# A change to a kernel

A Trainium2 kernel in raw Bass. Each change is traced through the code before it is run; then its result is given, and at the end why.

## The inputs

From the reference program:

~~~python
D_MODEL = 1024
BATCH = 1
SEQ = 256
DEPTH = 2
DEC_BATCH = 8
DEC_SEQ = 4
PAST_LEN = 256
PAGE_SIZE = 128
HEAD_DIM = 64
H_A = 8
H_B = 8
MIX_W_EVEN = (H_A + H_B) * HEAD_DIM
DIL_PATTERNS = ((128, 1), (512, 4), (2048, 16))
WINDOW_MAX = 2048
DIL_Q_BLOCK = 64
SB_Q_BLOCK = 128
SB_BIAS_INIT = -6.0
H_C = 4
DK_C = 128
DV_C = 128
H_D = 16
P_D = 64
N_D = 64
G_D = 4
D_INNER_D = H_D * P_D
CONV_W = 4
CONV_DIM = D_INNER_D + 2 * G_D * N_D
MIX_W_ODD = H_C * DV_C + D_INNER_D
IN_W_ODD = 2 * H_C * DK_C + 2 * H_C * DV_C + D_INNER_D + CONV_DIM + H_D
CHUNK = 64
D_FF = 2816
N_EXPERTS = 8
TOP_K = 2
D_FF_E = 3584
N_EVEN = (DEPTH + 1) // 2
N_ODD = DEPTH // 2
EPS = 1e-6
kernel_name = 'hybrid_dilated_stickbreak_hgrn2_mamba2_step'
~~~

The reference program's inputs, by name, type and shape:

~~~text
x_prompt: float32 [1, 256, 1024]
x_sample: float32 [8, 4, 1024]
cache_win_k: float32 [8, 1, 256, 8, 64]
cache_win_v: float32 [8, 1, 256, 8, 64]
cache_sb_k: float32 [20, 1, 128, 8, 64]
cache_sb_v: float32 [20, 1, 128, 8, 64]
page_table: int32 [8, 2]
state_hgrn: float32 [8, 1, 4, 128, 128]
state_ssm: float32 [8, 1, 16, 64, 64]
state_conv: float32 [8, 1, 3, 1536]
norm_mix_even: float32 [1, 1024]
w_in_even: float32 [1, 1024, 3072]
w_out_even: float32 [1, 1024, 1024]
sb_bias: float32 [1, 8]
norm_ffn_even: float32 [1, 1024]
w1_ffn: float32 [1, 1024, 2816]
w3_ffn: float32 [1, 1024, 2816]
w2_ffn: float32 [1, 2816, 1024]
norm_mix_odd: float32 [1, 1024]
w_in_odd: float32 [1, 1024, 4624]
hgrn_lb_logits: float32 [2, 512]
hgrn_gain: float32 [1, 512]
conv_w: float32 [1, 4, 1536]
conv_b: float32 [1, 1536]
dt_bias: float32 [1, 16]
a_log: float32 [1, 16]
d_skip: float32 [1, 16]
ssm_gain: float32 [1, 1024]
w_out_odd: float32 [1, 1536, 1024]
norm_ffn_odd: float32 [1, 1024]
w_router: float32 [1, 1024, 8]
we1: float32 [1, 8, 1024, 3584]
we3: float32 [1, 8, 1024, 3584]
we2: float32 [1, 8, 3584, 1024]
norm_final: float32 [1024]
~~~

## The kernel

This version passes the check below. Parts that the changes do not touch are left out, as marked.

~~~python
from contextlib import ExitStack
import concourse.bass as bass
import numpy as np
from concourse import mybir
F32 = mybir.dt.float32
F32R = mybir.dt.float32r
I32 = mybir.dt.int32
ALU = mybir.AluOpType
ACT = mybir.ActivationFunctionType
AX = mybir.AxisListType.X
P = 128
D = 1024
DC = D // P
# ... lines 14 to 16 left out
T = TP + TS
# ... lines 18 to 26 left out
HM = 16
# ... lines 28 to 34 left out
EARLY_SLOTS = 3
CAP = 96
GROUP = 32
MAX_ITEMS = NE + 2 * T // (CAP + 1)
ITEMS = MAX_ITEMS + 1
GROUPS = 3 * ITEMS
# ... lines 41 to 46 stand in the diff
VEC = {"norm_mix_even": 0, "norm_ffn_even": 8, "norm_mix_odd": 16, "norm_ffn_odd": 24, "norm_final": 32,
       "hgrn_lb_logits": 40, "hgrn_gain": 48, "ssm_gain": 52, "conv_w": 60, "conv_b": 108}
NVEC = 120
CC = 12
WARM = 5
def shape_constants():
# ... lines 53 to 61 left out
    edge = GROUP * np.arange(GROUPS + 1)
    c["group_edge"] = np.tile(np.concatenate([edge - FAR, edge + 1]), (P, 1))
    within = p % GROUP - GROUP
# ... lines 65 to 68 left out
    c["quarter"] = p[:, None] // GROUP * 1.0
    c["quarter_less"] = c["quarter"] - 1
    c["unused_row"] = 4.0 * (2 * T + GROUP * (np.arange(GROUPS) % 3)[None, :] + (p % GROUP)[:, None]) + c["quarter"]
# ... lines 72 to 76 left out
    for h in range(HM):
# ... lines 78 to 124 left out
    at, out = 0, {}
# ... lines 126 to 129 left out
class Count:
    def __init__(self, sem):
        self.sem, self.total, self.base = sem, 0, 0
    def up(self, by=1):
        self.total += by
        return self.sem, by
    def at(self, n):
        assert self.base + n > 0
        return self.sem, self.base + n
    def all(self):
        return self.sem, self.total
class Kernel:
    def __init__(self, nc, ctx, ins, outs, core, attn):
        self.nc, self.ins, self.outs = nc, ins, outs
        self.ctx = ctx
        self.counts = {}
        self.core_at, self.core_n = columns(core)
        self.attn_at, self.attn_n = columns(attn)
        self.ps = ctx.enter_context(nc.psum_tensor("ps", [P, 8, 512], F32))
        self.residual = self.sb(ctx, "residual", [P, DC, T])
        self.act = self.sb(ctx, "act", [P, DC, T])
        self.core = self.sb(ctx, "core", [P, self.core_n])
        self.vec = self.sb(ctx, "vec", [P, NVEC])
        self.ones_wide = self.sb(ctx, "ones_wide", [P, T])
        self.blocks = self.weight_blocks()
# ... lines 155 to 160 stand in the diff
        return self.counts[name]
    def stage(self, **how):
        for c in self.counts.values():
            c.base = c.total
        return self.nc.Block(**how)
# ... lines 166 to 168 left out
    def table(self, name):
        a, b = self.attn_at[name]
        return self.attn[:, a:b]
    def weight_blocks(self):
        i = self.ins
        cols = lambda w, a, n: (w[0].rearrange("(k p) n -> p k n", p=P)[:, :, a:a + n], "cols", n)
        rows = lambda w, a, n: (w[0].rearrange("(k p) n -> p k n", p=P)[:, a:a + n, :], "rows", n)
# ... lines 176 to 179 left out
        blocks += [rows(i["w2_ffn"], 4 * n, min(4, FC - 4 * n)) for n in range(-(-FC // 4))]
        blocks += [cols(i["w_in_odd"], WCOLS * n, min(WCOLS, 4624 - WCOLS * n)) for n in IN_ODD_BLOCKS]
        blocks += [rows(i["w_out_odd"], 4 * n, 4) for n in range(3)]
        return blocks
    def slot(self, n, how, width):
        flat = self.ring[:, n % EARLY_SLOTS, :]
        if how == "cols":
            return flat[:, 0:DC * width].rearrange("p (k n) -> p k n", k=DC)
        if how == "rows":
            return flat[:, 0:width * D].rearrange("p (k n) -> p k n", k=width)
        return flat.rearrange("p (k w n) -> p k w n", k=DC, w=2)
    def stream(self, sp, upto):
        for n in range(self.issued, min(upto, len(self.blocks))):
# ... lines 193 to 203 left out
            self.landed[n] = loaded.sem, loaded.total
# ... lines 205 to 207 left out
def stage_load(k, bias, bias8, pages):
    nc, ins = k.nc, k.ins
    START = k.core_at["ones"][1]
    assert k.core_at["ident"] == (0, P) and START == 2 * P
    with ExitStack() as s:
        tok = k.sb(s, "tok", [P, 3, D])
        rows = k.sb(s, "rows", [P, P])
# ... lines 215 to 217 left out
        with k.stage() as block:
            @block.sync
            def _(sp):
                sp.dma_start(k.core[:, 0:START], ins["core_tables"][:, 0:START]).then_inc(*const_in.up(16))
                sp.dma_start(tok[:, 0:2, :], ins["x_prompt"][0].rearrange("(t p) d -> p t d", p=P)).then_inc(*x_in.up(16))
                sp.dma_start(tok[0:TS, 2, :], ins["x_sample"].rearrange("b t d -> (b t) d")).then_inc(*x_in.up(16))
# ... lines 224 to 230 left out
            def _(act):
                act.dma_start(rows[0:NVEC, :], ins["vectors"]).then_inc(*vec_in.up(16))
# ... lines 233 to 237 left out
            def _(pe):
# ... lines 239 to 244 left out
                for c in range(DC):
# ... lines 246 to 249 left out
                    for i, (a, n) in enumerate(TILES):
                        mm = pe.transpose(k.ps[:, 1 + c % 4, a:a + n], tok[0:n, i, P * c:P * c + P], ident[0:n, 0:n])
                    mm.then_inc(*turned.up())
                pe.wait_ge(*vec_in.at(16))
                pe.transpose(k.ps[:, 5, 0:NVEC], rows[0:NVEC, :], ident[0:NVEC, 0:NVEC]).then_inc(*turned.up())
# ... lines 255 to 264 left out
class Squares:
    def __init__(self, k):
        self.k, self.squared = k, k.count("squared")
# ... lines 268 to 275 left out
class Norm:
    def __init__(self, k, s, gain, parts=None):
        self.k, self.gain, self.parts = k, gain, parts
        self.rstd = k.sb(s, f"rstd_{gain}", [P, T])
        self.mean, self.root = k.count("mean"), k.count("root")
        self.normed, self.rounded, self.rest = k.count("normed"), k.count("x_rounded"), k.count("x_rest")
# ... lines 282 to 295 left out
    def apply(self, dve):
# ... lines 297 to 300 left out
        dve.tensor_scalar(self.rstd[:, :], k.ps[:, 0, 0:T], 1.0 / D, EPS, ALU.mult, ALU.add).then_inc(*self.mean.up())
# ... lines 302 to 314 left out
class Joined:
    def __init__(self, *bufs):
        self.bufs = list(bufs)
    def __getitem__(self, at):
        p, c, cols = at
        for buf in self.bufs:
            n = buf.shape[1]
            first = c.start if isinstance(c, slice) else c
            if first < n:
                return buf[p, c, cols]
            c = slice(c.start - n, c.stop - n) if isinstance(c, slice) else c - n
class SplitInput:
    def __init__(self, k, x, chunks, parts):
        self.x, self.parts, self.chunks, self.made = x, [Joined(p) for p in parts], chunks, 0
        self.rounded, self.rest = k.count("x_rounded"), k.count("x_rest")
    def round_pair(self, act, n):
        act.copy(self.parts[0][:, 2 * n:2 * n + 2, :], self.x[:, 2 * n:2 * n + 2, :]).then_inc(*self.rounded.up())
    def take_pair(self, dve, n):
        at = slice(2 * n, 2 * n + 2)
# ... lines 334 to 339 left out
class GroupNorm:
    def __init__(self, k, x, rs):
        self.k, self.x, self.rs = k, x, rs
        self.rooted, self.scaled = k.count("root"), k.count("out")
# ... lines 344 to 351 left out
class Split:
    def __init__(self, k, s, tag, halves, used, pieces=False):
        self.k, self.halves, self.used, self.pieces = k, halves, used, pieces
        self.hi = [k.sb(s, f"w_hi{n}{tag}", [P, SLOT // 2], F32R) for n in range(2)]
        self.lo = [k.sb(s, f"w_lo{n}{tag}", [P, SLOT // 2], F32R) for n in range(2)]
        self.hi_done, self.lo_done = k.count("hi_done"), k.count("lo_done")
# ... lines 358 to 367 left out
    def round_pieces(self, act, c):
        for h in range(2):
            n, first, raw, (a, _) = self.halves[h]
            at = slice(c * a // DC, (c + 1) * a // DC)
            if first and c == 0:
                act.wait_ge(*self.k.arrived(n))
            act.copy(self.view(self.hi, h)[:, at, :], raw[:, at, :]).then_inc(*self.hi_done.up())
# ... lines 375 to 390 left out
    def tile(self, out, h, j):
        cols = slice(P * j, P * j + P)
        return out, lambda c: self.view(self.hi, h)[:, c, cols], lambda c: self.view(self.lo, h)[:, c, cols]
    def round_hi(self, act, h):
        if h >= len(self.halves):
            return
        n, first, raw, _ = self.halves[h]
# ... lines 398 to 401 left out
        act.copy(self.view(self.hi, h), raw).then_inc(*self.hi_done.up())
# ... lines 403 to 408 left out
    def products(self, pe, out, h, cols, rows, x, first, last, source=None):
        hi, lo = self.view(self.hi, h), self.view(self.lo, h)
        for c, r in enumerate(rows):
# ... lines 412 to 416 left out
        for c, r in enumerate(rows):
            mm = pe.matmul(out, lo[:, c, cols], x[0][:, r, :], start=False, stop=last and c == len(rows) - 1)
        return mm
def gemm(k, tag, first, widths, x, copy_out, by_vector=False, upto=None, load_more=None, gain=None):
# ... lines 421 to 424 left out
    with ExitStack() as s:
# ... lines 426 to 430 left out
        with k.stage() as block:
# ... lines 432 to 438 left out
            def _(pe):
                if norm:
                    sp_.start_products(pe, norm, x, [[sp_.tile(k.ps[:, 2 * h + j, 0:T], h, j) for j in range(2)] for h in range(2)], [[done] * 2] * 2)
                for m in range(4 if norm else 0, chunks):
# ... lines 443 to 447 left out
                    sp_.products(pe, k.ps[:, m % 8, 0:T], h, slice(P * (m % 2), P * (m % 2) + P), range(DC), x, True, True,
# ... lines 449 to 470 left out
            def _(dve):
# ... lines 472 to 476 left out
                    for n in range(DC // 2):
                        source.take_pair(dve, n)
                for h in range(len(halves)):
                    sp_.take_lo(dve, h + 1)
                    for m in range(2 * h + (not by_vector), 2 * h + 2):
# ... lines 482 to 489 stand in the diff
        self.lg = flat[:, 2 * D + 64:2 * D + 88].rearrange("p (i e) -> p i e", i=3)
        self.chosen = flat[:, 2 * D + 88:2 * D + 112].rearrange("p (i e) -> p i e", i=3)
        self.sums = flat[:, 2 * D + 112:2 * D + 118].rearrange("p (u i) -> p u i", u=2)
        self.gt, self.eq = (work[:, 192 * n:192 * n + 192].rearrange("p (i e f) -> p i e f", i=3, e=NE) for n in range(2))
        self.junk = work[:, 512:1024]
        self.gain, self.gains_in = k.const("head_pair"), k.count("x_in")
        at = k.core_at["ssd_past"][0]
        self.last_gain = k.core[:, at:at + D]
        self.wr_in, self.weighted, self.scored, self.turned, self.added, self.step = (k.count(n) for n in (
            "router_in", "normed", "scored", "turned", "residual_added", "dve_step"))
    def turned_at(self, i, u):
        return self.k.ps[0:TILES[i][1], 1 + 3 * u + i, :]
    def load(self, sp):
        k = self.k
# ... lines 504 to 509 stand in the diff
        dve.memset(self.sums, 0.0).then_inc(*self.step.up())
        dve.memset(self.lg, 0.0).then_inc(*self.step.up())
        dve.wait_ge(*self.wr_in.at(16))
        dve.tensor_tensor(self.wr, self.wr, gain, ALU.mult).then_inc(*self.weighted.up())
    def score(self, pe, c):
# ... lines 515 to 556 left out
    def take(self, act):
        act.wait_ge(*self.step.at(1))
        act.wait_ge(*self.turned.at(1))
        act.copy(self.rows[0][:, 0:512], self.turned_at(0, 0))
        act.copy(self.rows[1][:, 0:512], self.turned_at(1, 0))
# ... lines 562 to 587 left out
def gemm_rows(k, tag, first, total, x, source=None, norm=None, head=None):
    half_done, added = k.count("row_half_done"), k.count("residual_added")
    nblocks = -(-total // 4)
    halves = [(first + n, j == 0, k.slot(first + n, "rows", min(4, total - 4 * n))[:, 2 * j:2 * j + 2, :], (2, D))
              for n in range(nblocks) for j in range(min(4, total - 4 * n) // 2)]
    last = len(halves) - 1
    with ExitStack() as s:
# ... lines 595 to 600 left out
        with k.stage() as block:
            sp_.start()
            @block.sync
            def _(sp):
                k.stream(sp, first + nblocks + EARLY_SLOTS)
                if head:
                    head.load(sp)
            @block.tensor
            def _(pe):
                for h in range(len(halves)):
                    pe.wait_ge(*sp_.hi_done.at(h + 1))
                    for m in range(DC):
                        mm = sp_.products(pe, k.ps[:, m, 0:T], h, slice(P * m, P * m + P), range(2 * h, 2 * h + 2), x,
# ... lines 614 to 616 left out
                        if head and h == last:
                            head.follow(pe, m)
                if not head:
                    squares.sums(pe)
            @block.scalar
            def _(act):
# ... lines 623 to 633 left out
                if head:
                    head.take(act)
# ... lines 636 to 640 left out
            def _(dve):
# ... lines 642 to 648 left out
                if head:
                    head.weigh(dve)
# ... lines 651 to 654 left out
                if head:
                    head.choose(dve)
# ... lines 657 to 675 left out
def stage_attention(k, qkv, v_tokens, k_tokens, keys, bias, bias8, pages):
# ... lines 677 to 679 left out
    W_S = PAST + TS
    with ExitStack() as s:
# ... lines 682 to 712 left out
        with k.stage() as block:
# ... lines 714 to 753 left out
            def _(pe):
# ... lines 755 to 802 left out
                def turn_keys(u, b):
                    if u >= UNITS:
                        return
                    pe.wait_ge(keys_in[b].sem, keys_by[u])
# ... lines 807 to 834 left out
                def mix_s(u):
                    pe.wait_ge(vals_in.sem, vals_by[u])
# ... lines 837 to 852 left out
                pe.matmul(k.ps[:, 7, 0:1], k.table("row_head")[0:8, :], bias8[:, :], start=True, stop=True).then_inc(*biased.up())
# ... lines 854 to 881 left out
            def _(dve):
# ... lines 883 to 889 left out
                def logits(i):
# ... lines 891 to 893 left out
                    if m == 0:
                        raw = k.ps[:, 0:2, :].rearrange("p a (b n) -> p (a b) n", b=2)[:, :, 0:W]
# ... lines 896 to 952 left out
                def logits_s(u):
                    dve.wait_ge(*scored_s.at(u + 1))
                    raw = k.ps[:, 7, 0:W_S]
# ... lines 956 to 958 left out
                    else:
                        dve.scalar_tensor_tensor(zs[:, :], raw, SCALE, part("stick_off_s", u), ALU.mult, ALU.add).then_inc(*z_ready_s.up())
# ... lines 961 to 973 left out
                def mask_s(u):
                    dve.wait_ge(*mixed_s.at(u + 1))
                    dve.tensor_tensor(own[:, :].rearrange("p (h d) -> p h d", h=8), k.ps[:, 7, :].rearrange("p (h d) -> p h d", h=8),
                                      k.table("own_head").unsqueeze(2).broadcast_to([P, 8, HD]), ALU.mult).then_inc(*masked_s.up())
# ... lines 978 to 1000 left out
                dve.tensor_scalar(k.table("stick_off_s"), k.table("stick_off_s"), stats[:, 3:4], None, ALU.add).then_inc(*dve_step.up())
# ... lines 1002 to 1028 left out
            def _(act):
# ... lines 1030 to 1041 left out
                def take_scores(i):
# ... lines 1043 to 1045 left out
                    W = P * (t + 1)
                    act.wait_ge(*scored.at(i + 1))
                    act.wait_ge(*weighed.at(i - 1))
                    for j in range(4):
                        h = 4 * g + 2 * (j % 2) + j // 2
                        raw = k.ps[:, j // 2, 256 * (j % 2):256 * (j % 2) + W]
# ... lines 1052 to 1054 left out
                    act.sem_inc(taken.sem, 1)
                    taken.up()
                def exps(i):
# ... lines 1058 to 1060 left out
                    W = P * (t + 1)
# ... lines 1062 to 1076 left out
                def stick(i):
                    if i < N_STEPS and steps[i][0] == 1:
                        W = P * (steps[i][1] + 1)
# ... lines 1080 to 1213 left out
def stage_in_odd(k, x, proj, conv_in, conv_in_s, dt, xc, hg, dta, par):
# ... lines 1215 to 1230 left out
    acum, wend = dta["acum"], dta["wend"]
# ... lines 1232 to 1236 left out
    with ExitStack() as s:
# ... lines 1238 to 1242 left out
        with k.stage() as block:
# ... lines 1244 to 1251 left out
            def _(sp):
# ... lines 1253 to 1256 left out
                sp.dma_start(dta["rows_dram"].ap(), acum[:, 0:TP]).then_inc(*k.count("vals_in").up(16))
                sp.dma_start(dta["rows_s_dram"].ap(), acum[:, TP:T]).then_inc(*k.count("vals_in").up(16))
# ... lines 1259 to 1296 left out
            def _(act):
# ... lines 1298 to 1303 left out
                def silu(c):
                    act.wait_ge(*tapped.at(c + 1))
                    act.activation(xc[:, c, :], xc[:, c, :], ACT.Silu).then_inc(*silued.up())
                def extra(g):
# ... lines 1308 to 1312 left out
                    if g == 6:
                        await_chunks(act, range(X, DT))
                        act.wait_ge(*placed.at(CC))
# ... lines 1316 to 1330 left out
                    if g == 12:
                        act.wait_ge(*diffed.at(2))
                        act.activation(wend[:, :], wend[:, :], ACT.Exp).then_inc(*ended.up())
# ... lines 1334 to 1351 left out
            def _(dve):
# ... lines 1353 to 1355 left out
                def conv(c0):
                    for j in range(1, 4):
                        for c in (c0, c0 + 1):
                            if j == 1:
                                dve.wait_ge(*first_tap.at(2 * c + 2))
                            else:
                                dve.wait_ge(dve_step.sem, dve_step.total - (1 if j == 3 and c > c0 else 2))
# ... lines 1363 to 1415 left out
                dve.tensor_copy(conv_in_s[:, :, :, 0:3],
                                k.ps[:, 7, 0:24 * CC].rearrange("p (c b r) -> p c b r", c=CC, r=3)).then_inc(*past.up())
# ... lines 1418 to 1778 left out
def load_rows(k, sp, dta, n):
    landed = k.count(f"keys_in{n % 2}")
    rows = dta["rows_dram"].ap()[4 * n:4 * n + 4, :].unsqueeze(0).broadcast_to([P, 4, TP])
    sp.dma_start(dta["rows"][:, n % 2, :, :], rows).then_inc(*landed.up(16))
    dta["rows_in"].append(landed.all())
def stage_ssd(k, proj, xc, dta, mixed_out, source):
    dtt, at_s, rows, rows_s, ebc = (dta[x] for x in ("tok", "tok_s", "rows", "rows_s", "ebc"))
    first_out = 4
    dve_step = k.count("dve_step")
    with ExitStack() as s:
# ... lines 1789 to 1826 left out
        with k.stage() as block:
# ... lines 1828 to 1840 left out
            def _(pe):
# ... lines 1842 to 1894 left out
                for i in range(2):
                    for c in range(2):
                        mm = pe.transpose(k.ps[:, 2, 256 * i + P * c:256 * i + P * c + P], xc[:, 8 + c, P * i:P * i + P], ident)
# ... lines 1898 to 1900 left out
                for q in range(4):
                    for J in range(2):
                        r = half(q // 2)
                        mm = pe.matmul(k.ps[quarter(q), 3 + q // 2, TS * J:TS * J + TS], xc[r, 8 + J, TP:T], xc[r, 10 + J, TP:T], start=True, stop=True,
# ... lines 1905 to 1955 left out
            def _(dve):
# ... lines 1957 to 1966 left out
                def take(j):
                    y = mixed_out[:, first_out + j, 0:TP]
                    dve.wait_ge(*n_["y_dot"].at(j + 1))
                    then(dve.scalar_tensor_tensor(y, xc[:, j, 0:TP], dta["skip"][:, j:j + 1], k.ps[:, 5 + j % 2, 0:TP], ALU.mult, ALU.add), n_["y_taken"])
                    dve.tensor_tensor(y, y, proj[:, Z + j, 0:TP], ALU.mult).then_inc(*n_["scaled"].up())
# ... lines 1972 to 2002 left out
                for par in range(2):
                    r, step = half(par), 2 * TS + NT
                    dve.tensor_copy(c_own[r, :, TS * par:TS * par + NB * step].rearrange("p g (b z) -> p g b z", b=NB)[:, :, :, 0:NT],
                                    xc[r, 10:12, TP:T].rearrange("p g (b t) -> p g b t", t=NT)).then_inc(*n_["placed"].up())
# ... lines 2007 to 2017 left out
                wend = at_s[:, 2, :, :].rearrange("p J u -> p (J u)").unsqueeze(2).broadcast_to([P, 4, 64])
                dve.wait_ge(*n_["inter_tok"].at(1))
                for i in range(2):
                    w = dtt[:, i, 32:48].unsqueeze(2).broadcast_to([P, HM, 64])
                    dve.tensor_tensor(by_head(xw[:, i, :]), by_head(xt[:, i, :]), w, ALU.mult).then_inc(*n_["xw"].up())
                dve.tensor_tensor(by_head(xs[:, 1, :, :].rearrange("p J n -> p (J n)")), by_head(xs[:, 0, :, :].rearrange("p J n -> p (J n)")), wend,
# ... lines 2024 to 2030 left out
                dve.tensor_tensor(ys[:, :, :], xc[:, 0:8, TP:T], dta["skip"][:, :].unsqueeze(2).broadcast_to([P, 8, TS]), ALU.mult).then_inc(*dve_step.up())
# ... lines 2032 to 2035 left out
                dve.tensor_tensor(mixed_out[:, first_out:first_out + 8, TP:T], ys[:, :, :], proj[:, Z:Z + 8, TP:T], ALU.mult).then_inc(*n_["scaled"].up())
# ... lines 2037 to 2061 left out
            def _(act):
                def decay(j):
# ... lines 2064 to 2068 left out
                    for u in range(2):
                        h = 2 * j + u
                        row = rows[:, j // 2 % 2, h % 4, :]
# ... lines 2072 to 2123 left out
def up_block(k, e, n, which, c):
    w = k.ins[which][0, e].rearrange("a (c p) f -> p (a c) f", p=P)
    return w[:, c, UP_COLS * n:UP_COLS * n + UP_COLS]
# ... lines 2127 to 2129 left out
def load_up(k, sp, moe, e, b):
    n, which, c = b // 16, ("we1", "we3")[b // 8 % 2], b % 8
    sp.dma_start(moe["up_ring"][:, c, :], up_block(k, e, n, which, c)).then_inc(k.count(f"up_loaded{c}").sem, 16)
def load_down(k, sp, moe, e, r):
    at = r % DOWN_SLOTS
    dst = moe["down_ring"][:, at, :].rearrange("p (a d) -> p a d", a=2)
    sp.dma_start(dst, down_block(k, e, r)).then_inc(k.count(f"down_loaded{at}").sem, 16)
def gather(k, pool, moe, at):
    xn = moe["xn_dram"].ap().rearrange("t (q n) -> (t q) n", q=4)
    for g in range(3):
        pool.indirect_dma_start(moe["raw"][:, g, :], None, xn, bass.IndirectOffsetOnAxis(at[:, g:g + 1], 0))\
            .then_inc(k.count("item_gathered").sem, 16)
def stage_experts(k, moe, head):
    UP, DOWN = 32, 14
# ... lines 2144 to 2150 stand in the diff
        hid = k.sb(s, "hid", [P, 3, FW])
        hidT = k.sb(s, "hid_t", [P, FEC, 3, GROUP])
        y = k.sb(s, "item_y", [P, 3, 256])
        tail = k.sb(s, "tail_rows", [TS, D])
        stat = k.sb(s, "row_stat", [P, 3, 2])
        tok = k.sb(s, "xn_tokens", [P, 3, D])
        rows = [head.rows[0], head.rows[1], tail[:, :]]
        first = [tok[0:n, i, :] for i, (_, n) in enumerate(TILES)]
# ... lines 2159 to 2172 left out
        small = k.sb(s, "small", [P, 3, 2])
        spare = hidT[:, :, :, :].rearrange("p f g t -> p (f g t)")
        at_slot = spare[:, D:D + 768].rearrange("p (u i s) -> p u i s", u=2, i=3)
        token_home = spare[:, D + 768:D + 768 + 12 * GROUPS].rearrange("p (u i n) -> p u i n", u=2, i=3)
        spare = hid[:, :, :].rearrange("p g f -> p (g f)")
# ... lines 2178 to 2183 stand in the diff
            "down_used", "xg_ready", "pick_ready", "item_gathered", "y_copied", "y_stored"))
        up_loaded = [k.count(f"up_loaded{c}").sem for c in range(UP_SLOTS)]
        down_loaded = [k.count(f"down_loaded{c}").sem for c in range(DOWN_SLOTS)]
        vals_in, rows_in, added, squared, ready, rooted, done, stored = (k.count(x) for x in (
            "vals_in", "rows_in", "residual_added", "squared", "mean", "root", "normed", "stored"))
# ... lines 2189 to 2191 left out
        def n_items(eng):
            return eng.value_load(table[0:1, ITEMS:ITEMS + 1], min_val=NE, max_val=MAX_ITEMS)
        def n_before_last(eng):
            return eng.value_load(table[0:1, ITEMS + 1:ITEMS + 2], min_val=NE - 1, max_val=MAX_ITEMS - 1)
        with k.stage() as block:
            xn_in = stored.at(48)
            @block.sync
            def _(sp):
                def free_up(i, b):
                    sp.wait_ge(up_used, i * UP + (b - UP_SLOTS + 2))
                def free_down(i, r):
                    sp.wait_ge(down_used, i * DOWN + (r + 1))
                def ups(i, e, blocks):
                    for b in blocks:
                        free_up(i, b)
                        load_up(k, sp, moe, e, b)
                def downs(i, e, blocks):
                    for r in blocks:
                        free_down(i, r)
                        load_down(k, sp, moe, e, r)
                def starts_of_next(i, e, blocks):
                    for b in blocks:
                        free_up(i, UP + b)
                        load_up(k, sp, moe, e, b)
                def expert(i):
# ... lines 2217 to 2223 stand in the diff
                    load_down(k, sp, moe, e, r)
                sp.wait_ge(*tabled.at(1))
                e_next = expert(1)
                starts_of_next(0, e_next, range(1))
                downs(0, e, late)
                starts_of_next(0, e_next, range(1, UP_SLOTS))
                last = n_before_last(sp)
                with sp.Fori(1, last) as i:
                    e, e_next = expert(i), expert(i + 1)
                    ups(i, e, range(UP_SLOTS, UP))
                    downs(i, e, range(DOWN_SLOTS))
                    starts_of_next(i, e_next, range(1))
                    downs(i, e, late)
                    starts_of_next(i, e_next, range(1, UP_SLOTS))
                def take_rows(u, dst, landed):
                    for i, (a, n) in enumerate(TILES):
                        sp.dma_start(dst[i], moe["y_dram"].ap()[T * u + a:T * u + a + n, :]).then_inc(*landed.up(16))
                e = slice(NE - 1, NE)
                ups(last, e, range(UP_SLOTS, UP))
# ... lines 2243 to 2247 left out
                for i, (a, n) in enumerate(TILES):
                    sp.wait_ge(*done.at(i + 1))
                    dst = k.outs[0][0, a:a + n, :] if i < 2 else k.outs[1].rearrange("b t d -> (b t) d")
                    sp.dma_start(dst, rows[i]).then_inc(*stored.up(16))
                sp.wait_ge(*stored.at(96))
            @block.gpsimd
            def _(pool):
                pool.sem_inc(up_used, 1)
                pool.sem_inc(down_used, DOWN_SLOTS)
# ... lines 2257 to 2261 left out
                with pool.Fori(0, items) as i:
# ... lines 2263 to 2266 left out
                    gather(k, pool, moe, moe["pick_now"])
# ... lines 2268 to 2270 left out
                    for g in range(3):
# ... lines 2272 to 2274 left out
                        pool.indirect_dma_start(moe["y_dram"].ap().rearrange("t (q n) -> (t q) n", q=4),
                                                bass.IndirectOffsetOnAxis(moe["home_now"][:, g:g + 1], 0), y[:, g, :], None).then_inc(y_stored, 16)
            @block.tensor
            def _(pe):
                def item(i, opening=False):
                    if not opening:
                        pe.wait_ge(xg_ready, i + 1)
                    for n in range(2):
                        for w in range(2):
                            pe.wait_ge(mult_done if w else silu_done, i * 2 + (n + 1))
                            for c in range(DC):
                                if opening and n == 0 and w == 0 and c == 4:
                                    pe.wait_ge(xg_ready, 1)
                                block_of = up_ring[:, c, :].rearrange("p (j s r) -> p s j r", s=4, r=GROUP)
                                pe.wait_ge(up_loaded[c], i * 64 + 16 * (2 * n + w + 1))
                                for g in range(3):
                                    for q in range(4):
                                        mm = pe.matmul(k.ps[32 * q:32 * q + 32, 3 * w + g, 0:FW].rearrange("p (j r) -> p j r", r=GROUP), xg[:, c, g, :], block_of[:, q, :, :],
                                                       start=c == 0, stop=c == DC - 1, skip_group_check=True)
                                mm.then_inc(up_used, 1)
                            if opening and n == 0 and w == 0:
                                find()
                    pe.wait_ge(item_taken, i + 1)
                    for r in range(DOWN):
                        if r % 7 == 0:
                            pe.wait_ge(hid_turned, i * 2 + (r // 7 + 2))
                        pe.wait_ge(down_loaded[r % DOWN_SLOTS], i * 32 + 16 * (r // DOWN_SLOTS + 1))
                        block_of = down_ring[:, r % DOWN_SLOTS, :].rearrange("p (a d) -> p a d", a=2)
                        for j in range(2):
                            for g in range(3):
                                for q in range(4):
                                    mm = pe.matmul(k.ps[32 * q:32 * q + 32, 6 + g // 2, 256 * (g % 2):256 * (g % 2) + 256],
                                                   hidT[:, 2 * r + j, g, :], block_of[:, j, 256 * q:256 * q + 256],
# ... lines 2308 to 2321 left out
                head.warm(pe, 2, 3)
                pe.wait_ge(*slotted.at(3))
                for c in range(DC):
                    if c % 4 == 0:
                        pe.wait_ge(*copied.at(1 + 3 * (c // 4)))
                    for i, (_, n) in enumerate(TILES):
                        mm = pe.matmul(k.ps[:, 3 * (c // 4), CAP * (c % 4):CAP * (c % 4) + CAP], rows[i][0:n, P * c:P * c + P], at_first[0:n, i, :],
# ... lines 2329 to 2343 left out
            def _(dve):
                def take_x(n):
                    dve.wait_ge(gathered, n * 48)
                    dve.transpose(xg[:, :, :, :].rearrange("p j g t -> p g j t"), raw[:, :, :].rearrange("p g (j r) -> p g j r", r=GROUP))\
# ... lines 2348 to 2356 left out
                then(dve.tensor_scalar(rstd[:, :], rstd[:, :], 1.0 / D, EPS, ALU.mult, ALU.add), averaged)
# ... lines 2358 to 2386 left out
                then(dve.scalar_tensor_tensor(n_past[:, :, :], n_past[:, :, :], -float(GROUP), home[:, :, :], ALU.mult, ALU.add))
# ... lines 2388 to 2401 left out
                then(dve.tensor_copy(table[:, :], ids[0:1, :]), tabled)
# ... lines 2403 to 2405 left out
                for i, (_, n) in enumerate(TILES):
                    for q in range(4):
                        quarter = lambda a: a.rearrange("p (c q r) -> p q c r", c=DC, q=4)[:, q, :, :]
                        dve.scalar_tensor_tensor(tok[0:n, i, 256 * q:256 * q + 256].rearrange("p (c r) -> p c r", c=DC), quarter(rows[i][0:n, :]),
                                                 rstd[0:n, i:i + 1], quarter(head.gain[0:n, :]), ALU.mult, ALU.mult).then_inc(*xn_made.up())
# ... lines 2411 to 2418 left out
                then(dve.tensor_reduce(moe["gate"][:, :, :], spot[:, :, :, :], AX, ALU.add))
                dve.wait_ge(*found.at(3))
                then(dve.tensor_scalar(pick[:, :], k.ps[:, 7, 64:64 + GROUPS], k.const("quarter"), None, ALU.add))
                homes = k.ps[:, 7, 64 + GROUPS:64 + 2 * GROUPS]
                then(dve.scalar_tensor_tensor(unused[:, :], homes, 0.0, k.const("unused_row"), ALU.is_equal, ALU.mult))
                then(dve.scalar_tensor_tensor(moe["home"][:, :], homes, k.const("quarter_less"), unused[:, :], ALU.add, ALU.max))
                dve.sem_inc(item_taken, 1)
                items = n_items(dve)
                with dve.Fori(0, items) as i:
                    for n in range(2):
# ... lines 2429 to 2432 left out
                        dve.transpose(hidT[:, JN * n:JN * n + JN, :, :].rearrange("p j g t -> p g j t"),
                                      hid[:, :, :].rearrange("p g (j r) -> p g j r", r=GROUP)).then_inc(hid_turned, 1)
                    dve.tensor_copy(moe["home_now"][:, :], moe["home"][:, bass.ds(i * 3, 3)])
                    dve.tensor_copy(moe["pick_now"][:, :], pick[:, bass.ds(i * 3 + 3, 3)]).then_inc(pick_ready, 1)
                    take_x(i + 1)
                for j, (_, n) in enumerate(TILES):
                    if j == 0:
                        dve.wait_ge(*vals_in.at(48))
                    dve.scalar_tensor_tensor(rows[j], first[j], moe["gate"][0:n, 0, j:j + 1], rows[j], ALU.mult, ALU.add)\
# ... lines 2442 to 2444 left out
                def add_second(j):
                    n = TILES[j][1]
                    dve.scalar_tensor_tensor(rows[j], second[j], moe["gate"][0:n, 1, j:j + 1], rows[j], ALU.mult, ALU.add)\
                       .then_inc(*added.up())
                def mean(j):
                    n = TILES[j][1]
                    dve.wait_ge(*squared.at(j + 1))
                    dve.tensor_scalar(stat[0:n, j, 0:1], stat[0:n, j, 0:1], 1.0 / D, EPS, ALU.mult, ALU.add).then_inc(*ready.up())
                def scale(j):
                    n = TILES[j][1]
                    dve.wait_ge(*rooted.at(2 * j + 2))
                    dve.scalar_tensor_tensor(rows[j], rows[j], stat[0:n, j, 1:2], head.last_gain[0:n, :], ALU.mult, ALU.mult)\
# ... lines 2457 to 2467 left out
            def _(act):
                head.square(act, 2, 1).then_inc(*summed.up())
                act.copy(tail[:, 0:512], head.turned_at(2, 0)).then_inc(*copied.up())
# ... lines 2471 to 2474 left out
                for i in range(3):
                    act.copy(rows[i][:, 512:D], head.turned_at(i, 1)).then_inc(*copied.up())
                act.wait_ge(*exp_in.at(1))
                act.activation(gate[:, :, :], gate[:, :, :], ACT.Exp).then_inc(*exped.up())
                for i, (a, n) in enumerate(TILES):
                    act.wait_ge(*xn_made.at(4 * i + 4))
                    act.dma_start(moe["xn_dram"].ap()[a:a + n, :], tok[0:n, i, :]).then_inc(*stored.up(16))
                act.wait_ge(*tabled.at(1))
                items = n_items(act)
                with act.Fori(0, items) as i:
# ... lines 2485 to 2488 left out
                    act.wait_ge(down_used, i * DOWN + (DOWN + DOWN_SLOTS))
# ... lines 2490 to 2492 left out
                def square(j):
                    n = TILES[j][1]
                    act.wait_ge(*added.at(3 + j + 1))
                    act.activation(first[j], rows[j], ACT.Square, accum_out=stat[0:n, j, 0:1]).then_inc(*squared.up())
# ... lines 2497 to 2509 left out
def program(nc, ins, outs, core, attn):
    with ExitStack() as ctx:
        k = Kernel(nc, ctx, ins, outs, core, attn)
        with ExitStack() as early:
# ... lines 2514 to 2527 left out
                stage_out_even(k, SplitInput(k, k.act, DC, parts_of(k, g, "_out_even", DC)))
            with ExitStack() as s:
                hidden = [k.sb(s, f"hidden{n}", [P, FC, T], F32R) for n in ("_hi", "_lo")]
                with ExitStack() as g:
                    parts = parts_of(k, g, "_up", DC)
# ... lines 2533 to 2544 stand in the diff
                dta["rows"] = k.sb(s, "decay_rows_all", [P, 2, 4, TP])
                dta["rows_s"] = k.sb(s, "decay_rows_samples", [P, 2, 2, TS])
                dta["ebc"] = k.sb(s, "ebc", [P, 8, TS])
                with ExitStack() as c:
                    conv_in = k.sb(c, "conv_in", [P, CC, TP + 3])
                    conv_in_s = k.sb(c, "conv_in_s", [P, CC, NB, NT + 3])
                    with ExitStack() as g:
                        parts = parts_of(k, g, "_in_odd", DC)
                        stage_in_odd(k, parts, proj, conv_in, conv_in_s, dt, xc, hg, dta, par)
                mixed_out = k.sb(s, "mixed_out", [P, 12, T])
                stage_hgrn(k, proj, hg, mixed_out, dt, dta, par)
                with ExitStack() as c:
# ... lines 2557 to 2567 stand in the diff
                   "xn_dram": nc.dram_tensor("xn_rows", [T, D], F32), "y_dram": nc.dram_tensor("y_rows", [2 * T + CAP, D], F32)}
            stage_experts(k, moe, head)
_INS = ['x_prompt', 'x_sample', 'cache_win_k', 'cache_win_v', 'cache_sb_k', 'cache_sb_v', 'page_table',
        'state_hgrn', 'state_ssm', 'state_conv', 'norm_mix_even', 'w_in_even', 'w_out_even', 'sb_bias',
        'norm_ffn_even', 'w1_ffn', 'w3_ffn', 'w2_ffn', 'norm_mix_odd', 'w_in_odd', 'hgrn_lb_logits',
        'hgrn_gain', 'conv_w', 'conv_b', 'dt_bias', 'a_log', 'd_skip', 'ssm_gain', 'w_out_odd',
        'norm_ffn_odd', 'w_router', 'we1', 'we3', 'we2', 'norm_final']
_OUTS = [(1, TP, D), (NB, NT, D), (1, 1, TP, 8, HD), (1, 1, TP, 8, HD), (NB, 1, NT, 8, HD), (NB, 1, NT, 8, HD),
         (1, 1, TP, 8, HD), (1, 1, TP, 8, HD), (NB, 1, NT, 8, HD), (NB, 1, NT, 8, HD),
         (1, 1, HC, P, P), (NB, 1, HC, P, P), (1, 1, HM, 64, 64), (NB, 1, HM, 64, 64), (1, 1, 3, 1536), (NB, 1, 3, 1536)]
def kernel(**inputs):
# ... lines 2579 to 2592 left out
    for i, shape in enumerate(_OUTS):
        outs.append(nc.dram_tensor(f"out_{i}_dram", shape, F32, kind="ExternalOutput").ap())
# ... lines 2595 to 2597 left out
~~~

## The check

Each version is built for the chip and then run in the instruction-level simulator with its race detector on. The run must end, and the outputs must be finite and agree with the reference within bounds. A version can fail by a data race, a semaphore race, a deadlock, NaN or inf, wrong values, a read of memory that it has not written, or a refusal by the build. The simulator fills memory that was never written with NaN and refuses most reads of bytes that still belong to an earlier tile.

## Change 1, to the kernel above

~~~diff
--- before.py
+++ after.py
@@ -41,6 +41,7 @@
 FAR = 4096.0
 UP_COLS = FE // 2
 UP_SLOTS = 8
+EARLY_UP = 6
 DOWN_SLOTS = 7
 IN_ODD_BLOCKS = (6, 7, 8, 9, 1, 0, 2, 3, 4, 5)
 DIL_PATTERNS = ((128, 1), (512, 4), (2048, 16))
@@ -155,6 +156,17 @@
         self.issued, self.landed, self.freed = 0, {}, {}
     def sb(self, ctx, name, shape, dt=F32):
         return ctx.enter_context(self.nc.sbuf_tensor(name, shape, dt))
+    def early_up(self, ctx):
+        self.up_at = self.next_at()
+        return self.sb(ctx, "odd_layer", [P, 39 * T])
+    def pad_to(self, ctx, at):
+        n = (at - self.next_at()) // 4
+        assert n >= 0
+        if n:
+            self.sb(ctx, "room_before_weights", [P, n])
+        assert self.next_at() == at
+    def next_at(self):
+        return -(-self.nc.sbuf_base // 32) * 32
     def count(self, name):
         if name not in self.counts:
             self.counts[name] = Count(self.ctx.enter_context(self.nc.semaphore(name)))
@@ -482,8 +494,8 @@
                         dve.wait_ge(*done.at(m + 1))
                         copy_out(dve, m).then_inc(*out[m % 2].up())
 class RouterHead:
-    def __init__(self, k, work):
-        self.k = k
+    def __init__(self, k, work, early_up):
+        self.k, self.early_up = k, early_up
         flat = k.act[:, :, :].rearrange("p c t -> p (c t)")
         self.rows = [flat[:, 0:D], flat[:, D:2 * D]]
         self.wr = flat[:, 2 * D:2 * D + 64].rearrange("p (c e) -> p c e", c=DC)
@@ -504,6 +516,8 @@
         sp.dma_start(self.wr, k.ins["w_router"][0].rearrange("(c p) e -> p c e", p=P)).then_inc(*self.wr_in.up(16))
         sp.dma_start(self.gain, k.ins["norm_ffn_odd"][0].unsqueeze(0).broadcast_to([P, D])).then_inc(*self.gains_in.up(16))
         sp.dma_start(self.last_gain, k.ins["norm_final"].unsqueeze(0).broadcast_to([P, D])).then_inc(*self.gains_in.up(16))
+        for c in range(EARLY_UP):
+            sp.dma_start(self.early_up[:, UP_COLS * c:UP_COLS * c + UP_COLS], up_block(k, slice(0, 1), 0, "we1", c)).then_inc(k.count(f"up_loaded{c}").sem, 16)
         sp.wait_ge(*self.gains_in.at(32))
     def weigh(self, dve):
         gain = self.k.vec[:, VEC["norm_ffn_odd"]:VEC["norm_ffn_odd"] + DC].unsqueeze(2).broadcast_to([P, DC, NE])
@@ -2144,7 +2158,7 @@
     JN = UP_COLS // P
     FW = UP_COLS // 4
     I = ITEMS
-    up_ring, down_ring, raw, table, pick = (moe[x] for x in ("up_ring", "down_ring", "raw", "table", "pick"))
+    raw, table, pick = (moe[x] for x in ("raw", "table", "pick"))
     lg, chosen, sums = head.lg, head.chosen, head.sums
     with ExitStack() as s:
         xg = k.sb(s, "item_x", [P, DC, 3, GROUP])
@@ -2178,6 +2192,9 @@
         past = spare[:, 0:6 * GROUPS + 6].rearrange("p (u i n) -> p u i n", u=2, i=3)
         at_group = spare[:, 512:512 + 6 * GROUPS].rearrange("p (u i n) -> p u i n", u=2, i=3)
         head.junk = spare[:, 800:800 + 512]
+        k.pad_to(s, k.up_at)
+        up_ring = moe["up_ring"] = k.sb(s, "up_ring", [P, UP_SLOTS, UP_COLS])
+        down_ring = moe["down_ring"] = k.sb(s, "down_ring", [P, DOWN_SLOTS, 2 * D])
         second = [down_ring[0:n, i // 2, D * (i % 2):D * (i % 2) + D] for i, (_, n) in enumerate(TILES)]
         up_used, silu_done, mult_done, hid_turned, item_taken = (k.count(x).sem for x in ("up_used", "silu_done", "mult_done", "hid_turned", "item_taken"))
         down_used, xg_ready, pick_ready, gathered, y_copied, y_stored = (k.count(x).sem for x in (
@@ -2217,7 +2234,7 @@
                     return bass.ds(sp.value_load(table[0:1, bass.ds(i, 1)], min_val=0, max_val=NE - 1), 1)
                 late = range(DOWN_SLOTS, DOWN)
                 e = slice(0, 1)
-                for b in range(UP_SLOTS):
+                for b in range(EARLY_UP, UP_SLOTS):
                     load_up(k, sp, moe, e, b)
                 ups(0, e, range(UP_SLOTS, UP))
                 for r in range(DOWN_SLOTS):
@@ -2533,12 +2550,14 @@
                     stage_ffn_up(k, parts, *hidden)
                 gemm_rows(k, "_down", 19, FC, hidden)
             with ExitStack() as s:
-                proj = k.sb(s, "proj", [P, 24, T])
-                dt = k.sb(s, "dt", [HM, T])
-                xc = k.sb(s, "xc", [P, CC, T])
+                early_up = k.early_up(s)
+                flat = early_up[:, :]
+                proj = flat[:, 0:24 * T].rearrange("p (c t) -> p c t", c=24)
+                xc = flat[:, 24 * T:36 * T].rearrange("p (c t) -> p c t", c=CC)
+                dt, acum, wend = (flat[0:HM, n * T:n * T + T] for n in (36, 37, 38))
                 par = k.sb(s, "dt_params", [HM, 4])
                 hg = {"k": k.act[:, 0:4, :], "g": k.act[:, 4:8, :]}
-                dta = {"acum": k.sb(s, "acum", [HM, T]), "wend": k.sb(s, "wend", [HM, T]), "tok": k.sb(s, "dt_tokens", [P, 2, 48]),
+                dta = {"acum": acum, "wend": wend, "tok": k.sb(s, "dt_tokens", [P, 2, 48]),
                        "skip": k.sb(s, "skip", [P, 8]), "sq": k.act, "tok_s": k.sb(s, "dt_samples", [P, 3, 2, 2]), "rows_in": [],
                        "rows_dram": nc.dram_tensor("decay_rows", [HM, TP], F32), "rows_s_dram": nc.dram_tensor("decay_rows_s", [HM, TS], F32)}
                 dta["last"] = proj[:, F_:F_ + 2, :].rearrange("p c t -> p (c t)")[:, 0:27 * CC].rearrange("p (c n) -> p c n", c=CC)
@@ -2557,11 +2576,10 @@
                     parts = parts_of(k, c, "_hgrn_out", 4)
                     source = SplitInput(k, mixed_out, 12, parts)
                     stage_ssd(k, proj, xc, dta, mixed_out, source)
-                    head = RouterHead(k, proj[:, 0:4, :].rearrange("p c t -> p (c t)"))
+                    head = RouterHead(k, dta["rows"][:, :, :, :].rearrange("p a b t -> p (a b t)"), flat)
                     gemm_rows(k, "_out_odd", 35, 12, None, source, GroupNorm(k, mixed_out[:, 4:12, :], k.act[:, 0:4, :]), head)
         with ExitStack() as s:
-            moe = {"up_ring": k.sb(s, "up_ring", [P, UP_SLOTS, UP_COLS]), "down_ring": k.sb(s, "down_ring", [P, DOWN_SLOTS, 2 * D]),
-                   "raw": k.sb(s, "item_raw", [P, 3, 256]),
+            moe = {"raw": k.sb(s, "item_raw", [P, 3, 256]),
                    "pick": k.sb(s, "item_pick", [P, GROUPS], I32),
                    "pick_now": k.sb(s, "item_pick_now", [P, 3], I32), "home": k.sb(s, "item_home", [P, GROUPS], I32), "home_now": k.sb(s, "item_home_now", [P, 3], I32),
                    "gate": k.sb(s, "token_gate", [P, 2, 3]), "table": k.sb(s, "item_table", [1, ITEMS + 2], I32),
~~~

### Trace

1. The hunks, in order.
 - `EARLY_UP = 6` is new.
 - `early_up`, `pad_to` and `next_at` are new allocator helpers. They record an SBUF address `up_at` and fill up to it.
 - `RouterHead` takes an extra `early_up` operand.
 - `RouterHead.load` gains six DMAs on SP into `early_up`, incrementing `up_loaded0..5` by 16.
 - `stage_experts` no longer takes the two rings from `moe`. It allocates them after `pad_to(s, k.up_at)`.
 - The opening SP loop becomes `range(EARLY_UP, UP_SLOTS)`.
 - `proj`, `xc`, `dt`, `acum` and `wend` become slices of one tensor `odd_layer` `[P, 39*T]`.
 - The router work area moves from `proj[:, 0:4]` to `dta["rows"]`.
 - `moe` loses its ring entries.

2. Sizes. T = 256 + 32 = 288, so `odd_layer` has 39·288 = 11232 words, or 44928 bytes. UP_COLS = 3584/2 = 1792. Six blocks take 10752 words (43008 bytes), and the last slice is 8960:10752. It lies inside 11232, so nothing runs past the row.

3. Do the slices of `odd_layer` collide? `proj` is 0:6912, `xc` 6912:10368, `dt` 10368:10656, `acum` 10656:10944, `wend` 10944:11232. They are disjoint and end at 39T. The small three use partitions 0:16, as `[HM, T]` did. The printed uses, such as `xc[r, 8 + J, TP:T]`, `acum[:, 0:TP]`, `wend[:, :]` and `proj[:, Z + j, 0:TP]`, are plain slicings, legal on an access pattern. The partition step stays one row of the tensor, which the Trainium skill's SBUF page demands. `dta["last"]` merges two adjacent chunks of stride T, which remains contiguous.

4. Address of the ring. Does slot c of `up_ring` fall on block c of `early_up`? `self.up_at = self.next_at()` is taken right before the allocation, rounded to 32. `pad_to` allocates `(at - next)/4` words per partition, both ends multiples of 32, then asserts `self.next_at() == at`. `up_ring` comes next, with slots of 1792 words: slot 5 starts at word 8960, the same as `UP_COLS * 5`. The addresses match, given that `sbuf_base` is the allocator's cursor, which the assertion itself checks.

5. Is `n >= 0`? At `early_up` the weight ring of the `early` stack is still allocated: three slots, of at least 4·1024 words each by the "rows" form, at least 49152 bytes. The final stack lies outside `early`. Below the pad it needs `raw` 3072, `xg` 3072, `hid` 3·448·4 = 5376, `hidT` 28·96·4 = 10752, `y` 3072, `tail` 4096 and `tok` 12288, together 41728. The small tables (`pick`, `home`, `gate`, `stat` and the like) add about 600. That leaves roughly 6.8 KB for lines 2159 to 2172, left out here. The total cannot be formed, but the visible names there (`at_first`, `rstd`, `home`) are small and several views sit in `spare`.

6. The top end. The rings take 57344 + 7·2048·4 = 57344, together 114688 bytes above `up_at`, against about 208 KiB usable. The same rings existed before beside the same small buffers, so growth is only the pad, under 7 KB by step 5. The width of `core` is not printed, so the sum stays open.

7. Which bytes do the early DMAs overwrite, and is anybody still using them? They cover all of `proj`, `xc`, `dt` and the first 96 columns of `acum`. They run inside the `_out_odd` stage. Its operands are `source` (over `mixed_out`, with `parts` in another stack), `GroupNorm(k, mixed_out[:, 4:12, :], k.act[:, 0:4, :])`, the weight ring, and the head. The one former user of `proj` there was the head's work area, which has moved. `head.rows`, `wr`, `lg`, `chosen` and `sums` are in `k.act`, and the gains are in `core`. Engine readers in `stage_ssd` end with its own Block before this one starts.

8. What of DMAs still reading `proj` or `acum`? `rows_dram` and `rows_s_dram` are written from `acum` in `stage_in_odd`, and the decay rows read back from DRAM feed stage_ssd. A store from `dta["last"]` may exist in omitted lines. The earlier layout helps here: rings placed at the bottom covered 112 KiB, past the end of the region holding `proj`, which began about 48 KiB up. SP wrote them as the first act of `stage_experts` with no wait except those on `up_used` and `down_used`. SP's part of `gemm_rows` is printed whole and has no wait for stores. So such a store was likely finished before the expert stage began, for instance by a wait in `stage_ssd` or before, or in the omitted ACT/DVE lines of `gemm_rows`. Of these, only the second could leave a race now. The printed lines do not decide it.

9. Router work area. `gt` and `eq` take words 0:384 and `junk` 512:1024. `dta["rows"]` has 2·4·256 = 2048 words. Its loads by `load_rows` feed ACT's `decay` in `stage_ssd`, a stage earlier, and the tensor stays allocated in stack `s`. In the expert stage `head.junk` is rebound to `spare` before any engine code is traced, so `head.square(act, 2, 1)` does not write into slot 6 or 7.

10. Slots 6 and 7 occupy bytes 43008 to 57344 past `up_at`. They overlap the tail of `acum`, `wend`, the small odd-layer tensors, `dta["rows"]`, and perhaps the start of `mixed_out`. SP fills them by `range(EARLY_UP, UP_SLOTS)` in the next Block, after `head.choose`. `down_ring` lies above, over `mixed_out` and split buffers whose engine users are likewise finished. Nothing in the expert stack below `up_at` touches slots 0 to 5, so the prefetched bytes survive.

11. Contents. `up_block(k, slice(0, 1), 0, "we1", c)` gives expert 0, first half, `we1`, chunk c. `load_up` with b = c < 8 gives n = 0, `we1`, chunk b: the same source and shape `[P, 1792]`. Block 8 is then `we3`, chunk 0, as PE expects for w = 1.

12. Semaphores. PE waits `up_loaded[c] >= i*64 + 16*(2*n + w + 1)`: 16 for the first, 32, 48, 64, then 80 for i = 1. For c = 0..5 the first 16 now comes from the earlier stage, for 6 and 7 from the loop. `k.count(name)` returns the same object, entered in the long-lived context. `stage()` changes only `base`, and these waits use the bare semaphore. Can two loads share one in flight? The second into slot 0 is b = 8, waiting `up_used >= 2`: one from Pool, one from PE's c = 0, w = 0 matmul, itself after the full 16. For b = 13, slot 5, `up_used >= 7` needs six PE increments, so c = 5 is used. In a middle item b − 6 + 32i follows the same rule. The full 16 means all data landed, as the Trainium skill's DMA page states, so reading across the stage boundary is ordered.

13. Neighbours on SP. `head.load` now has six extra starts before `sp.wait_ge(*self.gains_in.at(32))`. None waits, and `gains_in` receives only its own two increments of 16. No cycle forms. `stream(35 + 3 + 3)` is capped by `min(upto, len(self.blocks))`, so no further weight block enters the ring region.

14. Weighing. No printed line gives a certain fault. Open risks, by order met: a refusal from the pad assertion or space, then a race between a prefetch and an unfinished store from `proj`. The riskiest new access is the SP write over `proj` and `xc` during `_out_odd`. The Block boundary after `stage_ssd` and the move of the head's work area to `dta["rows"]` close it for engines, and PE's wait on `up_loaded[c]` closes the read. The forecast is that the version should pass.

Verdict before the run: it passes the check (chance of passing: 80 in 100).

### Result

The version read memory that it had not written, or went out of bounds.

~~~text
RuntimeError: Attempt to read data for sbuf tensor up_ring (id: 153) accessed memory that's potentially conflicting with
  - odd_layer (line 158, 
~~~

## Trying a fix

The message, cut after "line 158,", refuses a read through `up_ring` because bytes under it still belong to `odd_layer`; line 158 is the allocation in `sb`. No address is wrong: `pad_to` asserts `up_at`, so word 1792*c is slot c in both. But change 1's six DMAs in `RouterHead.load` write through `self.early_up`, a view of `odd_layer`, and the expert loop now starts at `EARLY_UP`, so slots 0 to 5 have no write through `up_ring` before PE's first read. Waiting for `up_loaded` orders the data but does not change the owner. The repair must let writer, reader and later refills of those slots share one tensor. Keeping the `odd_layer` view for six slots needs no more odd-layer space; enlarging it to eight would. `Joined` already selects a buffer by chunk.

~~~diff
--- before.py
+++ after.py
@@ -2194,5 +2194,7 @@
         head.junk = spare[:, 800:800 + 512]
         k.pad_to(s, k.up_at)
-        up_ring = moe["up_ring"] = k.sb(s, "up_ring", [P, UP_SLOTS, UP_COLS])
+        k.sb(s, "room_of_early_weights", [P, EARLY_UP * UP_COLS])
+        early_ring = head.early_up[:, 0:EARLY_UP * UP_COLS].rearrange("p (c n) -> p c n", c=EARLY_UP)
+        up_ring = moe["up_ring"] = Joined(early_ring, k.sb(s, "up_ring", [P, UP_SLOTS - EARLY_UP, UP_COLS]))
         down_ring = moe["down_ring"] = k.sb(s, "down_ring", [P, DOWN_SLOTS, 2 * D])
         second = [down_ring[0:n, i // 2, D * (i % 2):D * (i % 2) + D] for i, (_, n) in enumerate(TILES)]
~~~

Slots 0 to 5 are now written, refilled and read through `odd_layer`; slots 6 and 7 are written by `load_up` before their reads. The reserved room plus two slots is still 8*1792 words, so the space total is unchanged. Risks are using `odd_layer` after its allocation context closes, a left-out use of `up_ring` that `Joined` cannot index, and a store from `proj` still in flight. The printed uses all take one integer slot, so passing is likely. Chance of passing: 77 in 100.

The patched version passed the check.

The run confirms that the check accepts the six early blocks when they are read through the tensor that wrote them; no chip run is shown. The patch quiets the check: addresses, transfers and waits stay as they were. "must let writer, reader and later refills of those slots share one tensor" asks too much: a refill may go through another tensor if its reader does too. Given up is `up_ring` as one tensor.

## Why change 1 failed

The rule is the stated check, "refuses most reads of bytes that still belong to an earlier tile"; ownership follows the tensor of the last write. Before the change, `range(UP_SLOTS)` wrote all eight slots through the ring that PE reads, so each read met its own tensor's bytes. For the read refused here only the checker objects: the wait for the full 16 already orders it after the data.

The trace in hindsight. Step 14 went wrong: "No printed line gives a certain fault", "PE's wait on `up_loaded[c]` closes the read", and the forecast of a pass. Steps 4, 10 and 12 are true in what they state: the addresses match, the values stay in place, and the wait orders the read after the data. Step 14 took these three together for a legal read. None asked under which tensor the bytes were written, although three printed lines show it: the DMA destination, the fresh allocation and the shortened loop.

The arithmetic holds on recount: 44928 and 43008 bytes, 41728 for the listed buffers, and the waits 2 and 7 on `up_used`. The open risks of step 14, the pad assertion and a store still reading `proj`, rest on code that the patched version shares. It built and ran under the race detector, so neither appeared in simulation.

To carry over. When a prefetch fills a buffer through one tensor and a later stage reads it through another placed at the same address, trace which tensor name wrote each byte. Equal addresses and a correct wait do not satisfy this simulator's ownership check.
